# A change to a kernel

A Trainium2 kernel in Tile. Each change is traced through the code before it is run; then its result is given, and at the end why.

## The inputs

From the reference program:

~~~python
D_MODEL = 1024
BATCH = 1
SEQ = 256
DEPTH = 2
CTX_LEN = 256
GRID_W = 64
EPS = 1e-6
N_MOD = 6
A_HEADS = 8
A_DIM = 64
A_QBLOCK = 128
ROPE_THETA = 10000.0
B_HEADS = 8
B_DIM = 128
B_CHUNK = 64
SHORT_CONV = 5
C_WIDTH = 1024
C_BLOCKS = 16
LRU_C = 8.0
N_BRANCH = 3
P_HEADS = 8
P_KEYS = 128
P_EXPERTS = P_KEYS * P_KEYS
P_QDIM = 256
P_TOPK = 16
P_BLOCK = 128
A_QKV = 3 * A_HEADS * 2 * A_DIM
B_QKV = 3 * B_HEADS * B_DIM
IN_SPLITS = (A_QKV, B_QKV, B_HEADS * B_DIM, 2 * B_HEADS, 2 * B_HEADS, C_WIDTH, C_WIDTH, N_BRANCH * D_MODEL)
IN_WIDTH = A_QKV + B_QKV + B_HEADS * B_DIM + 4 * B_HEADS + 2 * C_WIDTH + N_BRANCH * D_MODEL
kernel_name = "hybrid_diffattn_gdn_rglru_peer_prefix_dit"
~~~

The reference program's inputs, by name, type and shape:

~~~text
x: float32 [1, 256, 1024]
c: float32 [1, 1024]
ctx: float32 [1, 256, 1024]
c_ctx: float32 [1024]
w_ada: float32 [2, 1024, 6144]
b_ada: float32 [2, 6144]
norm1_g: float32 [2, 1024]
norm2_g: float32 [2, 1024]
w_in: float32 [2, 1024, 12320]
attn_qn_g: float32 [2, 64]
attn_kn_g: float32 [2, 64]
lam_q1: float32 [2, 64]
lam_k1: float32 [2, 64]
lam_q2: float32 [2, 64]
lam_k2: float32 [2, 64]
attn_sub_g: float32 [2, 128]
gdn_conv_w: float32 [2, 5, 3072]
gdn_a_log: float32 [2, 2, 8]
gdn_dt_bias: float32 [2, 2, 8]
gdn_norm_g: float32 [2, 128]
lru_conv_w: float32 [2, 5, 1024]
lru_conv_b: float32 [2, 1024]
lru_w_r: float32 [2, 2, 16, 64, 64]
lru_b_r: float32 [2, 2, 1024]
lru_w_i: float32 [2, 2, 16, 64, 64]
lru_b_i: float32 [2, 2, 1024]
lru_lambda: float32 [2, 2, 1024]
w_branch: float32 [2, 3, 1024, 1024]
w_out: float32 [2, 1024, 1024]
peer_wq: float32 [2, 1024, 2048]
peer_subkeys: float32 [2, 8, 2, 128, 128]
peer_u: float32 [2, 16384, 1024]
peer_v: float32 [2, 16384, 1024]
~~~

## The kernel

This version passes the check below. Parts that the changes do not touch are left out, as marked.

~~~python
import math
from contextlib import ExitStack
import numpy as np
import concourse.bass as bass
from concourse import mybir
F32 = mybir.dt.float32
F32R = mybir.dt.float32r
BF16 = mybir.dt.bfloat16
I32 = mybir.dt.int32
U32 = mybir.dt.uint32
AF = mybir.ActivationFunctionType
ALU = mybir.AluOpType
AX = mybir.AxisListType
PSUM = bass.MemoryType.PSUM
P = 128
NTOK = 512
NC = 256
DEPTH = 2
EPS = 1e-6
CST = {}
_o = 0
for _n, _w in (("ident", 128), ("inclT0", 128), ("inclT1", 128), ("off64", 128), ("prot", 128), ("sel1", 16),
# ... lines 23 to 25 left out
CSTW = _o
B_AQ, B_AK, B_AV, B_BQ, B_BK, B_BV, B_Z, B_CX, B_CG, B_MG = 0, 8, 16, 24, 32, 40, 48, 56, 64, 72
class Net:
    def __init__(self, tc, ctx, I, out, dbg=None, stop=None):
        self.tc, self.nc, self.ctx, self.I, self.out = tc, tc.nc, ctx, I, out
# ... lines 31 to 35 left out
        pool = lambda name, **kw: ctx.enter_context(tc.tile_pool(name=name, **kw))
# ... lines 37 to 42 left out
    def nm(self, s):
        self.uid += 1
        return f"{s}_{self.uid}"
    def t(self, pool, shape, dt=F32, tag=None, bufs=1):
        return pool.tile(shape, dt, name=self.nm(tag), tag=tag, bufs=bufs)
    def mm(self):
        return self.t(self.pp, [P, 512], F32, "mm", 2)
    def acc(self):
        self.nacc += 1
        return self.t(self.pp, [P, 512], F32, "ac" + (self.th or "gx"[self.nacc % 2]), 1)
    def px(self):
        return self.t(self.pp, [P, 512], F32, "p" + (self.th or "x"), 2)
    def pg(self):
        return self.t(self.pp, [P, 512], F32, "pg", 2)
    th, nacc = None, 0
    def dbgout(self, name, ap):
        if name in self.dbg:
            self.nc.sync.dma_start(self.dbg[name], ap)
    def split(self, h, l, src, pool=False):
        self.S.copy(h, src)
        if pool:
            self.nc.gpsimd.tensor_tensor(l, src, h.bitcast(F32), ALU.subtract)
        else:
            self.V.tensor_tensor(l, src, h.bitcast(F32), ALU.subtract)
    def mm3(self, out, lh, ll, rh, rl, first, last):
        mm = self.T.matmul
        mm(out, lh, rh, start=first, stop=False)
        mm(out, lh, rl, start=False, stop=False)
        mm(out, ll, rh, start=False, stop=last)
    def rsqrt(self, pool, x, tag, n=3):
        V = self.V
        shp = list(x.shape)
        y = self.t(pool, shp, F32, tag + "y", 2)
        s = self.t(pool, shp, F32, tag + "s", 2)
        V.tensor_scalar(y.bitcast(I32), x.bitcast(I32), 1, None, ALU.arith_shift_right)
        V.tensor_scalar(y.bitcast(I32), y.bitcast(I32), -1.0, float(0x5F3759DF), ALU.mult, ALU.add)
        for _ in range(n):
            V.tensor_tensor(s, y, y, ALU.mult)
            V.scalar_tensor_tensor(s, s, -0.5, x, ALU.mult, ALU.mult)
            V.scalar_tensor_tensor(y, s, 1.5, y, ALU.add, ALU.mult)
        return y
    def wblock(self, dram):
        raw = self.t(self.wp, [P, 1024], F32, "wraw", 3)
        self.nc.sync.dma_start(raw, dram)
        wh = self.t(self.wp, [P, 1024], F32R, "wh", 2)
        wl = self.t(self.wp, [P, 1024], F32R, "wl", 2)
        self.wsum += self.wshare
        onp = self.wsum >= 1.0
        self.wsum -= 1.0 if onp else 0.0
        self.split(wh, wl, raw, onp)
        return wh, wl
    def tblock(self, ps, dram, t0, hl=None):
        hh, hlo = hl or (self.hh, self.hl)
        wh, wl = self.wblock(dram)
        for k in range(8):
            s = slice(k * P, (k + 1) * P)
            self.mm3(ps, wh[:, s], wl[:, s], hh[:, k, t0:], hlo[:, k, t0:], k == 0, k == 7)
    def consts(self):
        nc, V, cp = self.nc, self.V, self.cp
        c = cp.tile([P, CSTW], F32, name="cst")
        nc.sync.dma_start(c, self.I["cst"])
        self.C = {k: c[:, a:b] for k, (a, b) in CST.items()}
        self.identR = cp.tile([P, P], F32R, name="identR")
        V.tensor_copy(self.identR, self.C["ident"])
        self.selR = cp.tile([P, 32], F32R, name="selR")
        V.tensor_copy(self.selR, c[:, CST["sel1"][0]:CST["selh"][1]])
        self.onesR = cp.tile([P, P], F32R, name="onesR")
        ones = cp.tile([P, P], F32, name="ones")
        V.memset(ones, 1.0)
        self.ones = ones
        V.tensor_copy(self.onesR, ones)
        self.sel8 = cp.tile([8, 512], F32R, name="sel8R")
        with self.tc.tile_pool(name="s8p", bufs=1) as p:
            s8 = p.tile([8, 512], F32, name="s8")
            nc.sync.dma_start(s8, self.I["sel8"])
            V.tensor_copy(self.sel8, s8)
        self.mods = cp.tile([P, 2, 48, 2], F32, name="mods")
        self.q8 = cp.tile([P, 8], F32, name="q8")
        nc.sync.dma_start(self.q8, self.I["q8"])
    def ada_setup(self):
        nc, V, S = self.nc, self.V, self.S
        self.cs = self.cp.tile([P, 8, 2], F32, name="csil")
        nc.sync.dma_start(self.cs, self.I["cond"])
        self.bada = self.cp.tile([P, 2, 48], F32, name="bada")
        nc.sync.dma_start(self.bada, self.I["bada"].rearrange("l p m -> p l m"))
        th = self.cp.tile([P, 8, 2], F32, name="csth")
        S.activation(th, self.cs, AF.Tanh, scale=0.5)
        V.tensor_scalar(th, th, 0.5, 0.5, ALU.mult, ALU.add)
        V.tensor_tensor(self.cs, self.cs, th, ALU.mult)
    def ada(self, l, b):
        T = self.T
        ps = self.mm()
        for k in range(4):
            w = self.t(self.wp, [P, 2, 512], F32, "wraw", 3)
            self.nc.sync.dma_start(w, self.I["wada"][l, b, k])
            for i in range(2):
                T.matmul(ps[:2], self.cs[:, 2 * k + i], w[:, i], start=k + i == 0, stop=k + i == 4)
        row = self.t(self.wp, [2, 512], F32, "wl", 2)
        self.S.copy(row, ps[:2])
        pt = self.mm()[:, :8].rearrange("p (m c) -> p m c", c=2)
        for m in range(4):
            T.transpose(pt[:, m], row[:, m * P:(m + 1) * P], self.C["ident"][:2, :2])
        m = slice(4 * b, 4 * b + 4)
        self.V.tensor_tensor(self.mods[:, l, m], pt, self.bada[:, l, m].unsqueeze(2).to_broadcast([P, 4, 2]), ALU.add)
    def norm_sums(self, pool, x, t0, ks):
        self.r = lambda shape=None, dt=F32: self.t(pool, shape or [P, NTOK], dt, "hr", 8)
        if ks[0] == 0:
            self.nss = self.acc()
        for k in ks:
            self.ssq(x[:, k, t0:], self.nss[:8, :NTOK - t0], self.selR[:, 7:15], k == 0, k == 7)
    def hmod(self, pool, x, gname, l, mshift, mscale, t0):
        V, S = self.V, self.S
        g = self.t(pool, [P, 8], F32, "hg")
        self.nc.sync.dma_start(g, self.I[gname][l])
        A = self.t(pool, [P, 8, 2], F32, "hA")
        s0 = t0 // NC
        V.scalar_tensor_tensor(A[:, :, s0:], self.mods[:, l, 8 * mscale:8 * mscale + 8, s0:], 1.0,
                               g[:, :, None].to_broadcast([P, 8, 2 - s0]), ALU.add, ALU.mult)
        n = NTOK - t0
        rs = self.rowb(0, self.rows_rsqrt(self.nss[:8, :n], n, 1.0 / 1024, EPS), 0, n)
        self.hh = self.t(self.hp, [P, 8, NTOK], F32R, "hh")
        self.hl = self.t(self.hp, [P, 8, NTOK], F32R, "hl")
        for k in range(8):
            h = self.r([P, n])
            V.tensor_tensor(h, x[:, k, t0:], rs, ALU.mult)
            for sgi in range(s0, 2):
                a, b = sgi * NC - t0, (sgi + 1) * NC - t0
                S.activation(h[:, a:b], h[:, a:b], AF.Identity, scale=A[:, k, sgi:sgi + 1],
                             bias=self.mods[:, l, 8 * mshift + k, sgi:sgi + 1])
            self.split(self.hh[:, k, t0:], self.hl[:, k, t0:], h)
    def mixer(self, l, need):
        nc, V, S, T, I = self.nc, self.V, self.S, self.T, self.I
        self.l, self.need = l, need
        self.T0 = 0 if need else NC
        self.mgd = self.tc.dram_tile([P, 24, NTOK], F32, name=self.nm("mg"))
        self.ysd = [self.tc.dram_tile([P, 8, NTOK], F32, name=self.nm(f"ys{k}")) for k in range(3)]
        with ExitStack() as es:
            pool = lambda name: es.enter_context(self.tc.tile_pool(name=self.nm(name), bufs=1))
            mp, ring = pool("mx"), pool("ring")
            self.r = lambda shape=None, dt=F32: self.t(ring, shape or [P, NTOK], dt, "t" + self.th, self.RING[self.th])
            self.rg = lambda: self.t(ring, [P, 4, P], F32, "rg", 5)
            self.th = "g"
            self.mix_params(mp, l)
            self.gdn_gates(mp, l)
            gp, ap = pool("gdn"), pool("att")
            gs = [lambda j=j: self.merge_gate(ring, l, j) for j in range(24)]
            ad = [lambda b=b: self.ada(l, b) for b in range(4, 12)]
            if need:
                ad += [lambda b=b: self.ada(l + 1, b) for b in range(4)]
            g = self.chain(*(self.gdn_group(gp, l, i) for i in range(4)))
            x = self.chain(*(u for h in range(8) for u in (self.lru_chunk(l, h), self.att_head(ap, l, h))))
            f = self.chain(*(self.calls(us[i:i + 1]) for i in range(24) for us in (gs, ad)))
            self.weave(g, x, f, (24 + len(ad)) / 36)
            self.th = None
    RING = {"g": 6, "x": 8}
    RATE = {"in": (0.7, 0.07), "inv": (7, 5), "lev": (1, 0.25), "scan": (0.45, 0.12), "fin": (0.7, 0)}
    @staticmethod
    def chain(*gens):
        for g in gens:
            yield from g
    @staticmethod
    def calls(fs):
        for f in fs:
            f()
            yield
    def weave(self, g, x, f, fs):
        due = [0.0, 0.0]
        for kind in self.units(g, "g"):
            for i, (t, k) in enumerate(((x, 1.0), (f, fs))):
                due[i] += k * self.RATE[kind][i]
                n = int(due[i])
                due[i] -= n
                for _ in zip(range(n), self.units(t, "x")):
                    pass
        for _ in self.units(self.chain(f, x), "x"):
            pass
    def units(self, gen, th):
        while True:
            self.th = th
            u = next(gen, self)
            if u is self:
                return
            yield u
    def merge_gate(self, pool, l, j):
        T0, N = self.T0, NTOK - self.T0
        ps = self.mm()
        self.tblock(ps[:, :N], self.I["win"][l, B_MG + j], T0)
        th = self.t(pool, [P, N], F32, "mth", 1)
        self.S.activation(th, ps[:, :N], AF.Tanh, scale=0.5)
        self.nc.sync.dma_start(self.mgd[:, j, T0:], th)
    def mix_params(self, mp, l):
        nc, V, S, I = self.nc, self.V, self.S, self.I
        ld = lambda name, shape: self._ld(mp, name, shape, l)
        self.qkg = ld("qkg", [P, 2])
        self.subg = ld("subg", [P, 1])
        self.gcw = ld("gcw", [P, 24, 5])
        self.galog = ld("galog", [96, 2])
        self.gng = ld("gng", [P, 1])
        self.lcw = ld("lcw", [P, 8, 5])
        self.lcb = ld("lcb", [P, 8])
        self.lb = ld("lb", [P, 8, 4])
        self.llam = ld("llam", [P, 8, 2])
        lam_init = 0.8 - 0.6 * math.exp(-0.3 * l)
        V.tensor_scalar(self.subg, self.subg, 1.0 - lam_init, None, ALU.mult)
        V.tensor_scalar(self.gng, self.gng, 0.5, None, ALU.mult)
        V.tensor_scalar(self.lb, self.lb, 0.5, None, ALU.mult)
        lam4 = mp.tile([P, 4, 64], F32, name=self.nm("lam4"), tag="lam4")
        nc.sync.dma_start(lam4, I["lam4"][l].partition_broadcast(P))
        e = mp.tile([P, 2], F32, name=self.nm("lame"), tag="lame")
        for i in range(2):
            V.tensor_tensor_reduce(lam4[:, 2 * i], lam4[:, 2 * i], lam4[:, 2 * i + 1], 1.0, 0.0, ALU.mult, ALU.add, e[:, i:i + 1])
        S.activation(e, e, AF.Exp)
        self.nlam = mp.tile([P, 1], F32, name=self.nm("nlam"), tag="nlam")
        V.tensor_tensor(self.nlam, e[:, 1:2], e[:, 0:1], ALU.subtract)
        V.tensor_scalar(self.nlam, self.nlam, -lam_init, None, ALU.add)
        x = mp.tile([P, 8, 2], F32, name=self.nm("spx"), tag="spx")
        V.tensor_scalar(x, self.llam, -1.0, None, ALU.mult)
        sp = self.softplus(mp, x, "lsp")
        self.ch = mp.tile([P, 8, 2], F32, name=self.nm("ch"), tag="ch")
        V.tensor_scalar(self.ch, sp, -4.0, None, ALU.mult)
        self.nch = mp.tile([P, 8, 2], F32, name=self.nm("nch"), tag="nch")
        V.tensor_scalar(self.nch, sp, 4.0, None, ALU.mult)
    def _ld(self, mp, name, shape, l):
        t = mp.tile(shape, F32, name=self.nm(name), tag=name)
        self.nc.sync.dma_start(t, self.I[name][l])
        return t
    def softplus(self, pool, x, tag):
        V, S = self.V, self.S
        shp = list(x.shape)
        mk = lambda s: self.t(pool, shp, F32, tag + s)
        e, z, z2, p = mk("e"), mk("z"), mk("w"), mk("p")
        S.activation(e, x, AF.Abs)
        S.activation(e, e, AF.Exp, scale=-1.0)
        V.tensor_scalar(z, e, 2.0, None, ALU.add)
        V.reciprocal(z, z)
# ... lines 278 to 286 left out
    def gdn_gates(self, mp, l):
        nc, V, S, T, I = self.nc, self.V, self.S, self.T, self.I
        mk = lambda shape, tag, dt=F32: self.t(mp, shape, dt, tag)
        raw = self.t(self.wp, [P, 8, 96], F32, "wraw", 3)
        nc.sync.dma_start(raw, I["wba"][l])
        wh, wl = self.t(self.wp, [P, 8, 96], F32R, "wh", 2), self.t(self.wp, [P, 8, 96], F32R, "wl", 2)
        self.split(wh, wl, raw)
        ps = self.mm()
        for k in range(8):
            self.mm3(ps[:96], wh[:, k], wl[:, k], self.hh[:, k], self.hl[:, k], k == 0, k == 7)
        with self.tc.tile_pool(name=self.nm("gg"), bufs=1) as gp:
            bT = self.t(gp, [16, NTOK], F32, "bT")
            S.activation(bT, ps[:16], AF.Tanh, scale=0.5)
            V.tensor_scalar(bT, bT, 0.5, 0.5, ALU.mult, ALU.add)
            x = self.t(gp, [96, NTOK], F32, "gx")
            V.tensor_scalar(x, ps[:96], self.galog[:, 1:2], None, ALU.add)
            na = mk([96, 1], "na")
            S.activation(na, self.galog[:, 0:1], AF.Exp)
            V.tensor_scalar(na, na, -1.0, None, ALU.mult)
            sp = self.softplus(gp, x, "gsp")
            V.tensor_scalar(sp, sp, na, None, ALU.mult)
            G = self.t(gp, [96, 4, P], F32, "gG")
            D = self.t(gp, [96, 4, P], F32, "gD")
# ... lines 310 to 319 left out
            self.Gn, self.edl, self.bN, self.nbe = mk([P, 4, 16], "Gn"), mk([P, 4, 16], "edl"), mk([P, 4, 16], "bN"), mk([P, 4, 16], "nbe")
            self.nbN, self.nGn = mk([P, 4, 16], "nbN"), mk([P, 4, 16], "nGn")
            eg = self.t(gp, [P, 4, 16], F32, "eg")
            idt = self.C["ident"]
            for src, n, dst in ((G, 96, self.Gn), (D, 96, self.edl), (bT.rearrange("p (a b) -> p a b", a=4), 16, self.bN)):
                pt = self.px().rearrange("p (a b) -> p a b", a=4)
                for c in range(4):
                    T.transpose(pt[:, c, :n], src[:, c], idt[:n, :n])
                if n == 16:
                    S.copy(dst, pt[:, :, :n])
                else:
                    S.copy(dst[:, :, 0:8], pt[:, :, 32:40])
                    S.copy(dst[:, :, 8:16], pt[:, :, 64:72])
            V.tensor_scalar(self.nbN, self.bN, -1.0, None, ALU.mult)
            V.tensor_scalar(self.nGn, self.Gn, -1.0, None, ALU.mult)
            S.activation(self.edl, self.edl, AF.Exp)
            S.activation(eg, self.Gn, AF.Exp)
            for d in range(2):
                ed = eg[:, :, 8 * d:8 * d + 8]
                if d == 0:
                    V.scalar_tensor_tensor(self.nbe[:, :, 0:8], ed, -1.0, self.bN[:, :, 0:8], ALU.mult, ALU.mult)
                else:
                    V.tensor_scalar(self.nbe[:, :, 8:16], ed, -1.0, None, ALU.mult)
    def conv(self, ps, w, n, seg0, out, bias=None):
        V = self.V
        ns = 2 - seg0
        xs = self.r([P, n])
        self.S.copy(xs, ps[:, :n])
        x, o = (ap.rearrange("p (s t) -> p s t", s=ns) for ap in (xs, out))
        if bias is None:
            V.tensor_scalar(o, x, w[:, 2:3], None, ALU.mult)
        else:
            V.tensor_scalar(o, x, w[:, 2:3], bias, ALU.mult, ALU.add)
        for j in (0, 1, 3, 4):
            a, b = max(0, 2 - j), min(NC, NC + 2 - j)
            V.scalar_tensor_tensor(o[:, :, a:b], x[:, :, a + j - 2:b + j - 2], w[:, j:j + 1], o[:, :, a:b], ALU.mult, ALU.add)
    def ssq(self, x, ps, sel, first, last):
        n = x.shape[-1]
        sq, qh, ql = self.r([P, n]), self.r([P, n], F32R), self.r([P, n], F32R)
        self.S.activation(sq, x, AF.Square)
        self.split(qh, ql, sq)
        self.T.matmul(ps, sel, qh, start=first, stop=False)
        self.T.matmul(ps, sel, ql, start=False, stop=last)
    def rows_rsqrt(self, ps, n, scale, eps, post=None):
        V, S, T = self.V, self.S, self.T
        idt = self.C["ident"]
        c = n // P
        x8 = self.r([8, n])
        S.copy(x8, ps)
        pt = self.px().rearrange("p (a b) -> p a b", a=4)
        for k in range(c):
            T.transpose(pt[:, k, :8], x8[:, k * P:(k + 1) * P], idt[:8, :8])
        x = self.t(self.sp, [P, 4, 8], F32, "rqx", 2)[:, :c]
        V.tensor_scalar(x, pt[:, :c, :8], scale, eps, ALU.mult, ALU.add)
        y = self.rsqrt(self.sp, x, "rq")
        if post is not None:
            V.tensor_tensor(y, y, post[:, None, :].to_broadcast([P, c, 8]), ALU.mult)
        pb = self.px()
        for k in range(c):
            T.transpose(pb[:8, k * P:(k + 1) * P], y[:, k], idt)
        h, lo = self.r([8, n], F32R), self.r([8, n], F32R)
        self.split(h, lo, pb[:8, :n])
        return h, lo
    def rowb(self, row, hl, lo, hi):
        b = self.px()
        h, lw = hl
        n = h.shape[0]
        lhs = self.identR[:n, row:row + 1].to_broadcast([n, P])
        self.T.matmul(b[:, :hi - lo], lhs, h[:, lo:hi], start=True, stop=False)
        self.T.matmul(b[:, :hi - lo], lhs, lw[:, lo:hi], start=False, stop=True)
        return b[:, :hi - lo]
    def gdn_group(self, gp, l, g):
        nc, V, S, T, I = self.nc, self.V, self.S, self.T, self.I
        mk = lambda shape, tag, dt=F32, bufs=1: self.t(gp, shape, dt, tag, bufs)
        idt = self.C["ident"]
        T0 = self.T0
        c0 = T0 // P
        N = NTOK - T0
        v4 = lambda ap: ap.rearrange("p (a b) -> p a b", b=P)
        qT, kT = mk([P, 2, NTOK], "qT"), mk([P, 2, NTOK], "kT")
        kN, vN = mk([P, 2, 4, P], "kN"), mk([P, 2, 4, P], "vN")
        ss = self.acc()
        for hh in range(2):
            h = 2 * g + hh
            for w in (1, 0, 2):
                t0 = T0 if w == 0 else 0
                n = NTOK - t0
                ps = self.mm()
                self.tblock(ps[:, :n], I["win"][l, (B_BQ, B_BK, B_BV)[w] + h], t0)
                cv, th = self.r([P, n]), self.r([P, n])
                self.conv(ps, self.gcw[:, 8 * w + h], n, t0 // NC, cv)
                S.activation(th, cv, AF.Tanh, scale=0.5)
                if w == 2:
                    vT = self.r()
                    V.scalar_tensor_tensor(vT, th, 1.0, cv, ALU.add, ALU.mult)
                    pt = self.px()
                    for c in range(4):
                        T.transpose(pt[:, c * P:(c + 1) * P], vT[:, c * P:(c + 1) * P], idt)
                    S.activation(vN[:, hh].rearrange("p a b -> p (a b)"), pt, AF.Copy, scale=0.5)
                else:
                    dst = (qT, kT)[w][:, hh, t0:]
                    V.scalar_tensor_tensor(dst, th, 1.0, cv, ALU.add, ALU.mult)
                    row = 2 * hh + w
                    self.ssq(dst, ss[:8, t0:], self.selR[:, 7 - row:15 - row], hh == 0 and w == 1, hh == 1 and w == 0)
                yield "in"
        rs = self.rows_rsqrt(ss[:8], NTOK, 1.0, 4 * EPS, self.q8)
        for hh in range(2):
            for w in range(2):
                t0 = T0 if w == 0 else 0
                dst = (qT, kT)[w][:, hh, t0:]
                V.tensor_tensor(dst, dst, self.rowb(2 * hh + w, rs, t0, NTOK), ALU.mult)
            pt = self.px()
            for c in range(4):
                T.transpose(pt[:, c * P:(c + 1) * P], kT[:, hh, c * P:(c + 1) * P], idt)
            S.copy(kN[:, hh].rearrange("p a b -> p (a b)"), pt)
            yield "in"
        W, X = mk([P, 16, P], "W"), mk([P, 16, P], "X")
        QK, qg = mk([P, 4, 4, P], "QK"), mk([P, 4, 4, P], "qg")
        egl = mk([P, 4, 4], "egl", F32, 2)
        for hh in range(2):
            h = 2 * g + hh
            Ws = []
            for d in range(2):
                hd = 2 * hh + d
                hc = slice(8 * d + h, 8 * d + h + 1)
                gr = v4(self.rowb(32 + 32 * d + h, (self.Gh, self.Gl), 0, NTOK))
                E, EG = self.rg(), self.rg()
                e0 = c0 if d == 0 else 0
                for c in range(e0, 4):
                    V.tensor_scalar(E[:, c], gr[:, c], self.Gn[:, c, hc], 0.0, ALU.subtract, ALU.min)
                Ew = E
                if d == 0:
                    Ew = self.rg()
                    for c in range(4):
                        S.activation(Ew[:, c], gr[:, c], AF.Relu, bias=self.nGn[:, c, hc])
                    S.activation(Ew, Ew, AF.Exp, scale=-1.0)
                S.activation(EG, gr, AF.Exp)
                S.activation(E[:, e0:], E[:, e0:], AF.Exp)
                edge = P - 1 if d == 0 else 0
                V.tensor_copy(egl[:, hd].unsqueeze(2), EG[:, :, edge:edge + 1])
                V.tensor_tensor(qg[:, hd, c0:], v4(qT[:, hh])[:, c0:], EG[:, c0:], ALU.mult)
                m = self.C[f"inclT{d}"][:, None, :].to_broadcast([P, 4 - c0, P])
                V.tensor_tensor(QK[:, hd, c0:], E[:, c0:], m, ALU.mult)
                Ws.append(Ew)
                yield "in"
            pkk, pkq = v4(self.pg()), v4(self.pg())
            for c in range(4):
                kc = kT[:, hh, c * P:(c + 1) * P]
                T.matmul(pkk[:, c], kc, kc, start=True, stop=True)
                if c >= c0:
                    T.matmul(pkq[:, c], kc, qT[:, hh, c * P:(c + 1) * P], start=True, stop=True)
            for d in range(2):
                hd = 2 * hh + d
                hc = slice(8 * d + h, 8 * d + h + 1)
                for c in range(4):
                    V.scalar_tensor_tensor(W[:, hd * 4 + c], pkk[:, c], self.nbN[:, c, hc], Ws[d][:, c], ALU.mult, ALU.mult)
                V.tensor_tensor(QK[:, hd, c0:], QK[:, hd, c0:], pkq[:, c0:], ALU.mult)
            yield "in"
        self.unit_inverse(gp, W, X)
        yield "inv"
        yield from self.gdn_levels(gp, W, X)
        for hh in range(2):
            h = 2 * g + hh
            St = [None, None]
            seen = set()
            for si in range(4):
                for d in range(2):
                    hd = 2 * hh + d
                    c = ((0, 1, 2, 3), (1, 0, 3, 2))[d][si]
                    cs = slice(c * P, (c + 1) * P)
                    hc = slice(8 * d + h, 8 * d + h + 1)
                    b = self.pg()
                    bc = self.bN[:, c, hc]
                    R = vN[:, hh, c]
                    if d == 0:
                        R = mk([P, P], "R0", F32, 1)
                        S.activation(R, vN[:, hh, c], AF.Copy, scale=bc)
                    if si:
                        T.matmul(b[:, 0:P], kT[:, hh, cs], St[d], start=True, stop=True)
                        R2 = mk([P, P], "R", F32, 2)
                        V.scalar_tensor_tensor(R2, b[:, 0:P], self.nbe[:, c, hc], R, ALU.mult, ALU.add)
                        R = R2
                    T.matmul(b[:, P:2 * P], X[:, hd * 4 + c], R, start=True, stop=True)
                    vn = mk([P, P], "vn", F32, 2)
                    if d == 0:
                        S.copy(vn, b[:, P:2 * P])
                    else:
                        S.activation(vn, b[:, P:2 * P], AF.Copy, scale=bc)
                    if si < 3:
                        kd = mk([P, P], "kd", F32, 2)
                        S.activation(kd, kN[:, hh, c], AF.Copy, scale=self.edl[:, c, hc])
                        T.matmul(b[:, 3 * P:], kd, vn, start=True, stop=True)
                        S2 = mk([P, P], "S", F32, 4)
                        if si == 0:
                            S.copy(S2, b[:, 3 * P:])
                        else:
                            V.scalar_tensor_tensor(S2, St[d], egl[:, hd, c:c + 1], b[:, 3 * P:], ALU.mult, ALU.add)
                    if c >= c0:
                        po = b[:, 2 * P:3 * P]
                        if si:
                            T.matmul(po, St[d], qg[:, hd, c], start=True, stop=False)
                        T.matmul(po, vn, QK[:, hd, c], start=si == 0, stop=True)
                        o = qT[:, hh, cs]
                        if c in seen:
                            V.tensor_tensor(o, o, po, ALU.add)
                        else:
                            S.copy(o, po)
                            seen.add(c)
                    if si < 3:
                        St[d] = S2
                    yield "scan"
        so = self.acc()
        for hh in range(2):
            self.ssq(qT[:, hh, T0:], so[:8, :N], self.selR[:, 7 - hh:15 - hh], hh == 0, hh == 1)
        rs = self.rows_rsqrt(so[:8, :N], N, 1.0 / P, EPS)
        yield "fin"
        for hh in range(2):
            h = 2 * g + hh
            ps = self.mm()
            self.tblock(ps[:, :N], I["win"][l, B_Z + h], T0)
            th, y = self.r([P, N]), self.r([P, N])
            S.activation(th, ps[:, :N], AF.Tanh, scale=0.5)
            V.scalar_tensor_tensor(th, th, 1.0, ps[:, :N], ALU.add, ALU.mult)
            V.scalar_tensor_tensor(y, qT[:, hh, T0:], self.gng, self.rowb(hh, rs, 0, N), ALU.mult, ALU.mult)
            V.tensor_tensor(y, y, th, ALU.mult)
            nc.sync.dma_start(self.ysd[1][:, h, T0:], y)
            yield "fin"
    def unit_inverse(self, gp, W, X):
        nc, V = self.nc, self.V
        d1 = self.tc.dram_tile([4, 16, 32, 32], F32, name=self.nm("dblk"))
        d2 = self.tc.dram_tile([4, 16, 32, 32], F32, name=self.nm("dinv"))
        for b in range(4):
            s = slice(32 * b, 32 * b + 32)
            nc.sync.dma_start(d1[b].rearrange("u i j -> i u j"), W[s, :, s])
        nc.gpsimd.memset(X, 0.0)
        A = self.t(gp, [64, 32, 32], F32, "inv")
        tm = self.t(gp, [64, 272], F32, "invt", 1)
        nc.sync.dma_start(A, d1.rearrange("b u i j -> (b u) i j"))
        nc.gpsimd.affine_select(A, A, [[1, 32], [-1, 32]], ALU.is_gt, 0.0, base=0, channel_multiplier=0)
        nc.gpsimd.memset(A.rearrange("p i j -> p (i j)")[:, ::33], 1.0)
        for j in range(1, 31):
            m = 31 - j
            t = tm[:, :m * j].rearrange("p (a b) -> p a b", b=j)
            nc.gpsimd.tensor_tensor(t, A[:, j + 1:, j:j + 1].to_broadcast([64, m, j]), A[:, j:j + 1, :j].to_broadcast([64, m, j]),
                                    ALU.mult)
            nc.gpsimd.tensor_tensor(A[:, j + 1:, :j], A[:, j + 1:, :j], t, ALU.add)
        nc.sync.dma_start(d2.rearrange("b u i j -> (b u) i j"), A)
        for b in range(4):
            s = slice(32 * b, 32 * b + 32)
            nc.sync.dma_start(X[s, :, s], d2[b].rearrange("u i j -> i u j"))
    def gdn_levels(self, gp, W, X):
        V, S, T = self.V, self.S, self.T
        mk = lambda shape, tag, bufs=1: self.t(gp, shape, F32, tag, bufs)
        idt = self.C["ident"]
        v4 = lambda ap: ap.rearrange("p (a b) -> p a b", a=4)
        H = 64
        lo, up = slice(0, H), slice(H, P)
        for hd in range(4):
            d = hd % 2
            us = slice(4 * hd, 4 * hd + 4)
            Wu, Xu = W[:, us], X[:, us]
            pt = v4(self.pg())
            for c in range(4):
                T.transpose(pt[:, c], Xu[:, c], idt)
            xt = self.rg()
            S.copy(xt, pt)
            B = self.rg()
            V.tensor_tensor(B, Wu, self.C["off64"][:, None, :].to_broadcast([P, 4, P]), ALU.mult)
            pp = v4(self.pg())
            for c in range(4):
                T.matmul(pp[:, c], B[:, c], xt[:, c], start=True, stop=True)
            p = self.rg()
            S.copy(p, pp)
            pf, pq = v4(self.pg()), v4(self.pg())
            xs = mk([P, 4, H], "xs", 2)
            p2 = mk([H, 4, H], "p2", 2)
            for c in range(4):
                if d == 0:
                    T.matmul(pf[:, c], Xu[:, c], p[:, c], start=True, stop=True)
                    T.matmul(pq[lo, c, lo], p[lo, c, lo], Xu[lo, c, lo], start=True, stop=True)
                else:
                    T.matmul(pf[:, c], p[:, c], Xu[:, c], start=True, stop=True)
                    T.matmul(pq[up, c, lo], Xu[up, c, up], p[up, c, up], start=True, stop=True)
            if d == 0:
                V.tensor_tensor(xs[lo], Xu[lo, :, lo], pq[lo, :, lo], ALU.add)
                V.tensor_tensor(Xu, xt, pf, ALU.add)
                r22 = lambda c: Xu[up, c, up]
            else:
                V.tensor_tensor(xs[up], xt[up, :, up], pq[up, :, lo], ALU.add)
                V.tensor_tensor(Xu, Xu, pf, ALU.add)
                r22 = lambda c: xs[up, c]
            pr = v4(self.pg())
            for c in range(4):
                T.matmul(pr[lo, c, lo], Wu[up, c, lo], r22(c), start=True, stop=True)
            S.copy(p2, pr[lo, :, lo])
            for c in range(4):
                if d == 0:
                    T.matmul(pr[lo, c, up], xs[lo, c], p2[:, c], start=True, stop=True)
                else:
                    T.matmul(pr[up, c, lo], p2[:, c], Xu[lo, c, lo], start=True, stop=True)
            if d == 0:
                S.copy(Xu[lo, :, up], pr[lo, :, up])
            else:
                S.copy(Xu[up, :, lo], pr[up, :, lo])
            yield "lev"
    def lru_chunk(self, l, m):
        nc, V, S, T, I = self.nc, self.V, self.S, self.T, self.I
        T0, N = self.T0, NTOK - self.T0
        ps = self.mm()
        self.tblock(ps, I["win"][l, B_CX + m], 0)
        xc, xh, xl = self.r(), self.r(None, F32R), self.r(None, F32R)
        self.conv(ps, self.lcw[:, m], NTOK, 0, xc, self.lcb[:, m:m + 1])
        self.split(xh, xl, xc)
        yield
        raw = self.t(self.wp, [P, 4, P], F32, "wraw", 3)
        nc.sync.dma_start(raw, I["lw"][l, m])
        wh, wl = self.t(self.wp, [P, 4, P], F32R, "wh", 2), self.t(self.wp, [P, 4, P], F32R, "wl", 2)
        self.split(wh, wl, raw)
        hs = []
        for d in range(2):
            th = []
            for i in range(2):
                pg = self.px()
                j = 2 * d + i
                self.mm3(pg, wh[:, j], wl[:, j], xh, xl, True, True)
                t = self.r()
                S.activation(t, pg, AF.Tanh, scale=0.5, bias=self.lb[:, m, j:j + 1])
                th.append(t)
            ch, nch = self.ch[:, m, d:d + 1], self.nch[:, m, d:d + 1]
            a, ta = self.r(), self.r()
            S.activation(a, th[0], AF.Exp, scale=ch, bias=ch)
            S.activation(ta, th[0], AF.Tanh, scale=nch, bias=nch)
            q = th[0]
            S.activation(q, a, AF.Square)
            V.scalar_tensor_tensor(q, q, 1.0, ta, ALU.add, ALU.mult)
            S.activation(q, q, AF.Sqrt, scale=0.25)
            b = th[1]
            V.scalar_tensor_tensor(b, b, 1.0, xc, ALU.add, ALU.mult)
            V.tensor_tensor(b, b, q, ALU.mult)
            h = self.r()
            if d == 0:
                V.tensor_tensor_scan(h, a, b, 0.0, ALU.mult, ALU.add)
            else:
                rv = lambda t, s: t[:, s * NC:(s + 1) * NC][:, ::-1]
                V.tensor_tensor_scan(rv(h, 0), rv(a, 0), rv(b, 0), 0.0, ALU.mult, ALU.add)
                V.tensor_tensor_scan(rv(h, 1), rv(a, 1), rv(b, 1), h[:, 0:1], ALU.mult, ALU.add)
            hs.append(h)
            yield
        pg = self.mm()
        self.tblock(pg[:, :N], I["win"][l, B_CG + m], T0)
        x = pg[:, :N]
        g, y = self.r([P, N]), self.r([P, N])
        S.activation(g, x, AF.Gelu_apprx_tanh)
        V.tensor_tensor(y, hs[0][:, T0:], hs[1][:, T0:], ALU.add)
        V.tensor_tensor(y, y, g, ALU.mult)
        nc.sync.dma_start(self.ysd[2][:, m, T0:], y)
        yield
    def att_head(self, ap, l, h):
        nc, V, S, T, I = self.nc, self.V, self.S, self.T, self.I
        mk = lambda shape, tag, dt=F32, bufs=1: self.t(ap, shape, dt, tag, bufs)
        idt = self.C["ident"]
        T0, N = self.T0, NTOK - self.T0
        raw = mk([P, 2, NTOK], "araw")
        ss = self.acc()
        for w in (1, 0):
            t0 = T0 if w == 0 else 0
            ps = self.mm()
            self.tblock(ps[:, :NTOK - t0], I["win"][l, (B_AQ, B_AK)[w] + h], t0)
            S.copy(raw[:, w, t0:], ps[:, :NTOK - t0])
            self.ssq(raw[:, w, t0:], ss[:8, t0:], self.selR[:, 22 - 2 * w:30 - 2 * w], w == 1, w == 0)
        rs = self.rows_rsqrt(ss[:8], NTOK, 1.0 / 64, EPS)
        hl = []
        for w in range(2):
            t0 = T0 if w == 0 else 0
            pb = self.px()
            sl = self.sel8[:, w * P:(w + 1) * P]
            T.matmul(pb[:, t0:], sl, rs[0][:, t0:], start=True, stop=False)
            T.matmul(pb[:, t0:], sl, rs[1][:, t0:], start=False, stop=True)
            x = raw[:, w]
            V.scalar_tensor_tensor(x[:, t0:], x[:, t0:], self.qkg[:, w:w + 1], pb[:, t0:], ALU.mult, ALU.mult)
            pr = self.px()
            xl = x[:, NC:]
# ... lines 702 to 706 left out
            xh_, xl_ = mk([P, NTOK], f"qkh{w}", F32R), mk([P, NTOK], f"qkl{w}", F32R)
            self.split(xh_[:, t0:], xl_[:, t0:], x[:, t0:])
            hl.append((xh_, xl_))
        yield
        ps = self.mm()
        self.tblock(ps, I["win"][l, B_AV + h], 0)
# ... lines 713 to 718 left out
        self.split(vh, vl, pt)
        yield
        oA = mk([P, NTOK], "oA")
        (qh, ql), (kh, kl) = hl
        for sg in range(T0 // NC, 2):
# ... lines 724 to 726 left out
            for qi in range(2):
# ... lines 728 to 747 left out
                self.split(ah[:, :kc, qs], al[:, :kc, qs], pt[:, :kc])
                yield
            po = self.px()[:, :NC]
            for c in range(kc):
                cs = slice(c * P, (c + 1) * P)
                self.mm3(po, vh[:, cs], vl[:, cs], ah[:, c], al[:, c], c == 0, c == kc - 1)
            S.copy(oA[:, sg * NC:(sg + 1) * NC], po)
        so = self.acc()
        self.ssq(oA[:, T0:], so[:8, :N], self.selR[:, 7:15], True, True)
        rs = self.rows_rsqrt(so[:8, :N], N, 1.0 / P, EPS)
        y = self.r([P, N])
        V.scalar_tensor_tensor(y, oA[:, T0:], self.subg, self.rowb(0, rs, 0, N), ALU.mult, ALU.mult)
        nc.sync.dma_start(self.ysd[0][:, h, T0:], y)
        yield
    def merge(self, l, x, npool):
        nc, V, S, I = self.nc, self.V, self.S, self.I
        T0, N = self.T0, NTOK - self.T0
        with self.tc.tile_pool(name=self.nm("mg"), bufs=1) as p:
# ... lines 766 to 768 left out
            for k in (2, 1, 0):
# ... lines 770 to 774 left out
                for d in range(8):
                    pb = (self.mm, self.acc)[d % 2]()
                    th = mk([P, N], "mth", F32, 4)
                    nc.sync.dma_start(th, self.mgd[:, 8 * k + d, T0:])
# ... lines 779 to 794 left out
    def residual(self, src, x, gate, T0):
        for sg in range(T0 // NC, 2):
            a, b = sg * NC, (sg + 1) * NC
            self.V.scalar_tensor_tensor(x[:, a:b], src[:, a - T0:b - T0], gate[:, sg:sg + 1], x[:, a:b], ALU.mult, ALU.add)
    def peer(self, l, T0, x):
        N = NTOK - T0
        gd = self.tc.dram_tile([N // self.TS, P, P, self.TS], F32, name=self.nm("gate"))
        hd = self.tc.dram_tile([self.REARLY, P, N], F32, name=self.nm("early"))
        with self.tc.tile_pool(name=self.nm("gel"), bufs=1) as gl:
            with self.tc.tile_pool(name=self.nm("rt"), bufs=1) as rp:
                self.route(rp, l, T0, N, gd, gl, hd)
            with self.tc.tile_pool(name=self.nm("pv"), bufs=1) as vp:
                self.experts(vp, gl, l, T0, N, gd, hd, x)
    REARLY = 64
    TS = 32
    def expert_h(self, gl, l, j, T0, N):
        ps = self.mm()[:, :N]
        self.tblock(ps, self.I["u"][l, j], T0)
        e = self.t(gl, [P, N], F32, "ge", 4)
        self.S.activation(e, ps, AF.Gelu_apprx_tanh)
        return e
    def early(self, gl, l, T0, N, hd, n):
        self.wshare = 0.0
        for j in range(self.jearly, min(self.REARLY, self.jearly + n)):
            self.nc.gpsimd.dma_start(hd[j], self.expert_h(gl, l, j, T0, N))
        self.jearly += n
        self.wshare = 0.0
    def route(self, rp, l, T0, N, gd, gl, hd):
        nc, V, S, T, I = self.nc, self.V, self.S, self.T, self.I
        mk = lambda shape, tag, dt=F32, bufs=1: self.t(rp, shape, dt, tag, bufs)
        idt, iota = self.C["ident"], self.C["iota"]
        NG = N // P
# ... lines 827 to 830 left out
        def top16(vals, idx, src, work):
            V.max(vals[:, 0:8], src)
            V.max_index(idx[:, 0:8], vals[:, 0:8], src)
            V.match_replace(work, vals[:, 0:8], src, -3.0e38)
            V.max(vals[:, 8:16], work)
            V.max_index(idx[:, 8:16], vals[:, 8:16], work)
        tv, ti = mk([P, NG, 16, 16], "tv"), mk([P, NG, 16, 16], "ti", U32)
        ss = self.acc()
        for hc in range(16):
            ps = self.mm()[:, :N]
# ... lines 841 to 843 left out
            if hc == 8:
                ssl, ss = ss, self.acc()
            row = hc % 8
            self.ssq(q, ss[:8, :N], self.selR[:, 7 - row:15 - row], row == 0, row == 7)
# ... lines 848 to 864 left out
        def select(g):
            V.tensor_tensor(tv[:, g], tv[:, g], rsN[:, g].unsqueeze(2).to_broadcast([P, 16, 16]), ALU.mult)
            bv, bi = mk([P, 8, 16], "bv"), mk([P, 8, 16], "bi", U32)
            for h in range(8):
# ... lines 869 to 871 left out
                top16(bv[:, h], bi[:, h], cand.rearrange("p a b -> p (a b)"), cw)
                yield
            gt, gs = mk([P, 8, 16], "gt"), mk([P, 8], "gs")
            V.tensor_tensor(gt, bv, bv[:, :, 0:1].to_broadcast([P, 8, 16]), ALU.subtract)
# ... lines 876 to 882 left out
            for w in range(2):
# ... lines 884 to 895 left out
                sel.append(ix)
                yield
            pt = self.px().rearrange("p (a b) -> p a b", a=4)
            for k, src in enumerate((sel[0], sel[1], gt.rearrange("p a b -> p (a b)"))):
# ... lines 900 to 905 left out
        for n in range(0, N, 4):
            if n % P == 0:
                nxt = select(n // P + 1) if n + P < N else iter(())
            if n % self.TS == 0:
                st = mk([P, P, self.TS], "st", F32, 2)
            pg = (self.px, self.pg, self.acc)[n // 4 % 3]().rearrange("p (a b) -> p a b", a=4)
            a4 = mk([P, 4, P], "oa", F32, 4)
            for k in range(self.OV):
# ... lines 914 to 917 left out
            for k in range(4):
                b = mk([P, P], "ob", F32, 8)
                V.tensor_scalar(b, iota, iT[:, 1, n + k:n + k + 1], iT[:, 2, n + k:n + k + 1], ALU.is_equal, ALU.mult)
                T.matmul(pg[:, k], a4[:, k], b, start=True, stop=True)
            m = n % self.TS
            S.copy(st[:, :, m:m + 4].rearrange("p j n -> p n j"), pg)
            if m + 4 == self.TS:
                nc.scalar.dma_start(gd[n // self.TS], st)
            if n % P % 8 == 0:
                next(nxt, None)
            if n % P == P - 4:
                for _ in nxt:
# ... lines 930 to 933 left out
    EV = 8
    OV = 2
    def gates(self, vp, N, gd, j):
        gt = self.t(vp, [P, N // self.TS, 4, self.TS], F32, "pgt", 2)
        self.nc.sync.dma_start(gt, gd[:, :, j:j + 4].rearrange("c i j n -> i c j n"))
        return gt
    def expert_terms(self, vp, gl, l, j, T0, N, hd, gt, nb):
        nc, I = self.nc, self.I
        mk = lambda shape, tag, dt=F32, bufs=1: self.t(vp, shape, dt, tag, bufs)
# ... lines 943 to 956 left out
    def experts(self, vp, gl, l, T0, N, gd, hd, x):
        nc, V, T = self.nc, self.V, self.T
        mk = lambda shape, tag, dt=F32, bufs=1: self.t(vp, shape, dt, tag, bufs)
        D = [slice(d * P, (d + 1) * P) for d in range(8)]
        order = [*range(self.REARLY, P), *range(self.REARLY)]
        if N == NC:
            LOOK = 1
            banks = [self.acc(), self.acc(), self.px(), self.px()]
            z = mk([P, P], "zero", F32R)
            V.tensor_scalar(z, self.identR.bitcast(F32), 0.0, None, ALU.mult)
# ... lines 967 to 969 left out
            for i in range(-LOOK, P):
# ... lines 971 to 978 left out
                for d in range(8):
                    ps = banks[d // 2][:, d % 2 * NC:d % 2 * NC + NC]
                    for t, (v, a) in enumerate(((vh, ah), (vh, al), (vl, ah))):
                        T.matmul(ps, v[:, D[d]], a, start=False, stop=i == P - 1 and d % 2 == 1 and t == 2)
            out = [banks[d // 2][:, d % 2 * NC:d % 2 * NC + NC] for d in range(8)]
        else:
            GB = 4
            acc = mk([P, 8, N], "pacc")
            for jg in order[::GB]:
                gt = self.gates(vp, N, gd, jg)
                ts = [self.expert_terms(vp, gl, l, j, T0, N, hd, gt, GB) for j in range(jg, jg + GB)]
                for d in range(8):
                    ps = self.acc()[:, :N]
                    for b, (vh, vl, ah, al) in enumerate(ts):
                        self.mm3(ps, vh[:, D[d]], vl[:, D[d]], ah, al, b == 0, b == GB - 1)
                    if jg == order[0]:
                        V.tensor_copy(acc[:, d], ps)
                    else:
                        V.tensor_tensor(acc[:, d], acc[:, d], ps, ALU.add)
            out = [acc[:, d] for d in range(8)]
        for d in range(8):
            self.residual(out[d], x[:, d], self.mods[:, l, 40 + d], T0)
            if l == DEPTH - 1:
                nc.sync.dma_start(self.out[:, d], x[:, d, T0:])
    def run(self):
# ... lines 1004 to 1007 left out
        pool = lambda n: self.tc.tile_pool(name=self.nm(n), bufs=1)
# ... lines 1009 to 1040 left out
def build(tc, I, out, dbg=None, stop=None):
    with ExitStack() as ctx:
        net = Net(tc, ctx, I, out, dbg, stop)
        net.run()
def prepare(i):
    f = lambda a: np.ascontiguousarray(a)
    L, D = DEPTH, 1024
    A = {}
    kc = lambda w: w.reshape(8, P, w.shape[1] // P, P).transpose(2, 1, 0, 3).reshape(w.shape[1] // P, P, 8 * P)
    col = lambda v, n: v.reshape(L, n, P).transpose(0, 2, 1)
    X = np.concatenate([i["ctx"][0], i["x"][0]], 0)
# ... lines 1052 to 1065 left out
    A["qkg"] = np.stack([np.tile(i["attn_qn_g"], (1, 2)), np.tile(i["attn_kn_g"], (1, 2))], 2)
# ... lines 1067 to 1119 left out
    put("cos", np.tile(np.cos(a64), (2, 1)))
    put("sin", np.tile(np.sin(a64), (2, 1)))
# ... lines 1122 to 1131 left out
def kernel(**inputs):
    import concourse.bacc as bacc
    import concourse.tile as tile
    from concourse.bass_utils import run_bass_kernel_spmd
    nc = bacc.Bacc("TRN2", target_bir_lowering=False, num_devices=1)
    arrays = prepare({k: np.asarray(v) for k, v in inputs.items()})
    aps = {k: nc.dram_tensor(f"in_{k}", a.shape, mybir.dt.from_np(a.dtype), kind="ExternalInput").ap() for k, a in arrays.items()}
    out = nc.dram_tensor("out_0", (P, 8, NC), F32, kind="ExternalOutput").ap()
# ... lines 1140 to 1145 left out
~~~

## The check

Each version is built for the chip and then run in the instruction-level simulator with its race detector on. The run must end, and the outputs must be finite and agree with the reference within bounds. A version can fail by a data race, a semaphore race, a deadlock, NaN or inf, wrong values, a read of memory that it has not written, or a refusal by the build. The simulator fills memory that was never written with NaN and refuses most reads of bytes that still belong to an earlier tile. Tile gives a tile its slot at its first write; tiles of one tag take their slots in the order in which the code first writes them, while other ready work may be reordered; a deadlock over slots is found when the kernel is built. The race detector takes semaphore waits and drains, with what follows from them, as order. Queue order serves between TensorE's matmuls and transposes, except in the row-tile case below; on another engine it does not order a compute instruction's write after an earlier compute instruction's read, whatever the distance. It also counts as data races, when nothing orders them, two engines on one PSUM bank and 32-partition quadrant, reads included; two matmuls from different row tiles of one tiling mode into one bank and quadrant; and two Pool instructions in which different Q7 cores both read or both write the same 16 partitions, the cores being counted from each operand's start partition. A wait on an engine's compute instruction covers its earlier compute instructions. Most reads of SBUF or PSUM bytes last written under another tensor's name are refused, padding included.

## Change 1, to the kernel above

~~~diff
--- before.py
+++ after.py
@@ -189,12 +189,25 @@
             ad = [lambda b=b: self.ada(l, b) for b in range(4, 12)]
             if need:
                 ad += [lambda b=b: self.ada(l + 1, b) for b in range(4)]
-            g = self.chain(*(self.gdn_group(gp, l, i) for i in range(4)))
+            g = self.gdn(gp, l)
             x = self.chain(*(u for h in range(8) for u in (self.lru_chunk(l, h), self.att_head(ap, l, h))))
             f = self.chain(*(self.calls(us[i:i + 1]) for i in range(24) for us in (gs, ad)))
             self.weave(g, x, f, (24 + len(ad)) / 36)
             self.th = None
     RING = {"g": 6, "x": 8}
+    def gdn(self, gp, l):
+        last = iter(())
+        for i in range(4):
+            cur = self.gdn_group(gp, l, i)
+            u = None
+            while u != "fin":
+                v = next(last, None)
+                if v:
+                    yield v
+                u = next(cur)
+                yield u
+            last = cur
+        yield from last
     RATE = {"in": (0.7, 0.07), "inv": (7, 5), "lev": (1, 0.25), "scan": (0.45, 0.12), "fin": (0.7, 0)}
     @staticmethod
     def chain(*gens):
@@ -488,7 +501,7 @@
                     c = ((0, 1, 2, 3), (1, 0, 3, 2))[d][si]
                     cs = slice(c * P, (c + 1) * P)
                     hc = slice(8 * d + h, 8 * d + h + 1)
-                    b = self.pg()
+                    b = (self.acc if (2 * si + d) % 3 == 2 else self.pg)()
                     bc = self.bN[:, c, hc]
                     R = vN[:, hh, c]
                     if d == 0:
@@ -528,6 +541,7 @@
                     if si < 3:
                         St[d] = S2
                     yield "scan"
+        yield "fin"
         so = self.acc()
         for hh in range(2):
             self.ssq(qT[:, hh, T0:], so[:8, :N], self.selR[:, 7 - hh:15 - hh], hh == 0, hh == 1)
~~~

### Trace

1. Hunks in order.
 - Mixer: `g = self.gdn(gp, l)` replaces the serial chain of four `gdn_group` generators.
 - New `gdn`: it alternates a unit of the previous group (`last`) with a unit of the current group (`cur`) until `cur` yields "fin". This touches every tag that two groups share: `qT`, `kT`, `kN`, `vN`, `W`, `X`, `QK`, `qg`, the ring tag `tg`, and the PSUM tags `mm`, `pg`, `acg`.
 - Scan: `b` comes from `self.acc` when `(2 * si + d) % 3 == 2`, else from `self.pg`. Shape [128, 512] is unchanged.
 - A new `yield "fin"` stands between the scan and `so = self.acc()`.

2. Unit counts of one group. There are six "in" from the projections, two "in" from the normalisation and six "in" from the decay block. Then come one "inv", four "lev", sixteen "scan" and the new "fin". The tail holds three more "fin": A (the `so` sums and `rows_rsqrt`), B (hh=0 output) and C (hh=1 output). The loop `while u != "fin"` therefore leaves each group suspended just before `so`, with A, B and C still to run.

3. Control flow for i=0. `last` is `iter(())`, so `next(last, None)` gives None and `if v` skips the yield. `cur` runs up to the new "fin". For i=1 the first trips are:
 - trip 1: A of group 0, then group 1's unit hh=0, w=1;
 - trip 2: B of group 0, then group 1's unit hh=0, w=0;
 - trip 3: C of group 0, then group 1's unit hh=0, w=2.
 From trip 4 on, `last` returns None. After i=3, `yield from last` drains the final tail. Every yielded kind is a key of `RATE`, so `weave` raises no KeyError.

4. Scan banks. Does `acc` collide with a live tile? The index 2*si+d runs 0 to 7, and 2 and 5 take `acc`, which under th "g" has tag `acg` with one slot. The group's `ss` was last read by `rows_rsqrt` before the scan. `so` of the same group is first written afterwards, in A. Each scan bank is finished before its own yield, so index 5's bank follows index 2's release. Thread x runs with th "x" and uses tag `acx`. Tags have separate slots, and the Trainium skill's PSUM page makes a bank 2 KiB per partition, which is exactly one [P, 512] fp32 tile. Closed.

5. `acg` across groups. Group 0's `so` is written in trip 1 (A) and read by `S.copy(x8, ps)` in that same unit. Group 1's `ss` calls `tile()` at the start of its first unit, and its first write is the ssq matmul of that unit, after A in code order. Closed by the order inside trip 1.

6. Which single-slot tiles does the tail still read? It uses `qT`, in `self.ssq(qT[:, hh, T0:], ...)` in A, and in `V.scalar_tensor_tensor(y, qT[:, hh, T0:], self.gng, ...)` in B for hh=0 and C for hh=1. `kT`, `kN`, `vN`, `X` and `QK` have their last reads in the scan, before the new "fin". Group 1 writes `kT` in trip 1, and its slot is free once the scan is done. `vN` of group 1 in trip 3 is likewise after the scan. These close; `qT` remains.

7. `qT` slot count: `mk = lambda shape, tag, dt=F32, bufs=1` and `mk([P, 2, NTOK], "qT")`, so one slot. Group 1's first write to its `qT` is in unit w=0, since the order is `for w in (1, 0, 2)`: `V.scalar_tensor_tensor(dst, th, 1.0, cv, ALU.add, ALU.mult)` with `dst = (qT, kT)[w][:, hh, t0:]`. That is trip 2. Group 0's last read of its `qT` is C, in trip 3. The new tile's first write is therefore placed in the code before the old tile's last reader, and must wait for it.

8. Can C simply be scheduled ahead of that write? C's own inputs do not depend on the new `qT`, and ready work may be reordered. So the shared tags decide. Ring tag `tg` has six slots (`RING = {"g": 6, ...}`), and its tiles are first written in code order. From trip 2's group 1 unit the first writes are `xs`, `cv`, `th`, and then, in `self.ssq(dst, ...)`, `sq`, `qh`, `ql`. From C they are `th`, then `y`: `th, y = self.r([P, N]), self.r([P, N])`.

9. Following the dependence:
 - C's `th` and `y` take `tg` slots only after `sq`, `qh` and `ql` of trip 2 have been first written.
 - `sq` is written by `S.activation(sq, x, AF.Square)` with x the new `qT[:, 0]`, so it needs the new `qT` write.
 - That write needs the slot of group 0's `qT`.
 - The slot is released after all accessors, including C's product into `y`, which reads old `qT[:, 1]`.
 - C's product is the first write of `y`, which stands behind `ql` in the tag order.
 The chain closes on itself. Six slots do not help, because the order within the tag, not the count, holds `y` back.

10. Does any line break the cycle? An earlier C would, but B and C are separated by `yield "fin"` at the end of the hh loop, and `gdn` takes exactly one tail unit per `cur` unit. A w=0 unit after trip 3 would also avoid it, but the tuple puts 0 second. In the old chain, C preceded all of group 1's units, so the same single slot served. Layer 1 with T0=256 has the same unit order. The cycle is met already at layer 0, group 1.

11. Could weaving with thread x change it? `units` sets `self.th` before each `next`, so x's tiles use ring tag `tx`, and x units fall between g units without reordering the g units. The cycle consists only of g-thread tiles, so it stays whatever x does.

12. Other shared tags, briefly. `rs` of A holds two `tg` slots until C. In trip 1 group 1's `xs`, `cv`, `th`, `sq`, `qh`, `ql` recycle through the other four, `xs` being released after the taps and `th` and `cv` after the `kT` product. `mm` has two slots and each projection bank is read out in its own unit. The `pg` tiles of `rowb` are consumed at once. No second obstacle appears there.

13. Weighing. The left-out lines do not touch these tags. The scan bank change closes. The `qT` wait against the ring order is certain on every schedule, since it follows from one slot and the code order of first writes, and it is met when the schedule is built, before any value is computed. The forecast is that the build finds a deadlock over the `qT` slot and the `tg` ring in group 1 of the first layer.

Verdict before the run: it deadlocks (chance of passing: 9 in 100).

### Result

The version deadlocked.

~~~text
DeadlockException: Deadlock detected!
Tile X_1531_6608 (needed by I-6957, InstMemset from kernel.py::568) is waiting for a slot of tag 'X' of pool 'gdn_129' (bufs=1); all of that tag's slots are held by X_890_3842.
Tile qT_732_3114 (needed by I-3277, InstTensorScalarPtr from kernel.py::434) is waiting for a slot of tag 'qT' of pool 'gdn_129' (bufs=1); all of that tag's slots are held by qT_131_554.
Tile mm_806_3476 (needed by I-3483, InstMatmult from kernel.py::69) is waiting for a slot of tag 'mm' of pool 'ps' (bufs=2); all of that tag's slots are held by mm_784_3358, mm_797_3427.
Tile wh_843_3639 (needed by I-3641, InstTensorCopy from kernel.py::62) is waiting for a slot of tag 'wh' of pool 'wts' (bufs=2); all of that tag's slots are held by wh_808_3479, wh_833_3589.
Tile wraw_899_3867 (needed by I-3868, InstDMACopy from kernel.py::86) is waiting for a slot of tag 'wraw' of pool 'wts' (bufs=3); all of that tag's slots are held by wraw_842_3637, wraw_850_3680, wraw_869_3774.
If the tiles on a line above must be live at the same time, raise bufs= for their tag or give some of them another tag.
  line 1154, in kernel: with tile.TileContext(nc) as tc:
~~~

## Trying a fix

Steps 7 to 9 found this fault: qT_732_3114, needed by I-3277 at line 434 in group 1's w=0 unit, waits for group 0's qT_131_554 in a one-slot tag. A repair must put that write behind tail C; taking w=0 third does so without another buffer.

~~~diff
--- before.py
+++ after.py
@@ -415,5 +415,5 @@
         for hh in range(2):
             h = 2 * g + hh
-            for w in (1, 0, 2):
+            for w in (1, 2, 0):
                 t0 = T0 if w == 0 else 0
                 n = NTOK - t0
~~~

Trip 3 now runs C before group 1's first write to qT, so C's ring tiles stand ahead of that write. The ssq group still opens with hh=0, w=1 and closes with hh=1, w=0. vN moves to trip 2, after the old scan's reads. The tail's two rows hold two of six ring slots, and four serve each unit in turn. No space is added; a fault hidden behind the deadlock remains the risk. Chance of passing: 88 in 100.

The patched version passed the check.

The run confirms that taking w=0 third clears the deadlock and that the check finds no second fault behind it; the patched version was not run on a chip. The patch cures the fault for the check and keeps the whole change, giving up only the earlier place of the w=0 projection. "A repair must put that write behind tail C" is false: a second `qT` slot would also free the write, its space untested.

## Why change 1 failed

The rule comes from the check's statement: a tile gets its slot at its first write, and tiles of one tag are first written in code order. The single slot comes from the default `bufs=1` in `mk`. A reader that must free the slot cannot itself wait, through its own scratch tiles, on the tile that needs it. In the starting kernel `chain` finished each group before the next began.

On a chip. The build stops while the instructions are being ordered, so no program exists and nothing reaches a chip.

The trace in hindsight. Steps 7 to 9 decided it, and they hold. Step 1 gives its list as every tag that two groups share, but it leaves out `wraw`, `wh`, `wl`, `rg` and `egl`, among others; the message prints waits on `wraw` and `wh`.

The results settle the `qT` wait between two groups. The ring part stays inferred, since no `tg` line is printed, though the passing order fits it. Step 13's "The left-out lines do not touch these tags" rested on unseen lines. The scan-bank change of step 4 stands unaltered in the patched version, which passed.

To carry over. When generators that share tags with a limited number of slots are interleaved, list the last reader of each old tile and the first writer of the tile that takes its slot, its successor, in traced order. Then check whether that reader's own scratch tiles stand behind tiles that need the successor.
